# A change to a kernel

A Trainium2 kernel in raw Bass. Each change is traced through the code before it is run; then its result is given, and at the end why.

## The inputs

From the reference program:

~~~python
D_MODEL = 1024
BATCH = 1
SEQ = 1024
DEPTH = 2
DEC_BATCH = 8
DEC_SEQ = 4
PAST_LEN = 4096
PAGE_SIZE = 128
N_HEADS = 8
HEAD_DIM = 64
N_KV_HEADS = 2
GROUP = N_HEADS // N_KV_HEADS
ATTN_W = N_HEADS * HEAD_DIM
KV_W = N_KV_HEADS * HEAD_DIM
CONV_W = D_MODEL - ATTN_W
CONV_K = 3
WINDOW = 128
BLOCK = 128
W_BUF = min(WINDOW, PAST_LEN)
ROPE_THETA = 10000.0
PLE_DIM = 256
EPS = 1e-6
SCALE = HEAD_DIM ** -0.5
NEG = -1e30
IN_W = 2 * ATTN_W + 2 * KV_W + 4 * CONV_W
SPLITS = (ATTN_W, ATTN_W + KV_W, ATTN_W + 2 * KV_W, 2 * ATTN_W + 2 * KV_W,
          2 * ATTN_W + 2 * KV_W + CONV_W, 2 * ATTN_W + 2 * KV_W + 2 * CONV_W,
          2 * ATTN_W + 2 * KV_W + 3 * CONV_W)
kernel_name = "hymba_swa_sink_shortconv_ple_step"
_drawn_inputs = setup_inputs
def setup_inputs(seed: int = 0) -> dict:
    key = jax.random.key(seed)
    ks = jax.random.split(key, 18)
    f32 = jnp.float32
    n = lambda k, s, sc: jax.random.normal(k, s, f32) * sc
    return {
        "x_prompt": n(ks[0], (BATCH, SEQ, D_MODEL), 1.0),
        "x_sample": n(ks[1], (DEC_BATCH, DEC_SEQ, D_MODEL), 1.0),
        "cache_k": n(ks[2], (DEPTH, DEC_BATCH, W_BUF, N_KV_HEADS, HEAD_DIM), 1.0),
        "cache_v": n(ks[3], (DEPTH, DEC_BATCH, W_BUF, N_KV_HEADS, HEAD_DIM), 1.0),
        "state_conv": n(ks[4], (DEPTH, DEC_BATCH, CONV_K - 1, CONV_W), 1.0),
        "p_prompt": n(ks[5], (DEPTH, BATCH, SEQ, PLE_DIM), 1.0),
        "p_sample": n(ks[6], (DEPTH, DEC_BATCH, DEC_SEQ, PLE_DIM), 1.0),
        "g_norm": 1.0 + n(ks[7], (DEPTH, D_MODEL), 0.05),
        "w_in": n(ks[8], (DEPTH, D_MODEL, IN_W), D_MODEL ** -0.5),
        "sinks": n(ks[9], (DEPTH, N_HEADS), 0.5),
        "conv_w": n(ks[10], (DEPTH, CONV_K, CONV_W), CONV_K ** -0.5),
        "w_out": n(ks[11], (DEPTH, D_MODEL, D_MODEL), D_MODEL ** -0.5),
        "w_pg": n(ks[12], (DEPTH, D_MODEL, D_MODEL), D_MODEL ** -0.5),
        "w_pp": n(ks[13], (DEPTH, PLE_DIM, D_MODEL), PLE_DIM ** -0.5),
        "g_final": 1.0 + n(ks[14], (D_MODEL,), 0.05),
    }
def setup_inputs(seed=0):
    import zlib
    import numpy as np
    out = dict(_drawn_inputs(seed))
    spreads = {}
    factors = {'sinks': 8.0}
    for name, (base, spread) in spreads.items():
        noise = np.random.default_rng([zlib.crc32(name.encode()), seed]).standard_normal(out[name].shape)
        drawn = base * np.exp(spread * noise) if base else spread * noise
        out[name] = __import__('jax').numpy.asarray(drawn.astype(out[name].dtype))
    for name, factor in factors.items():
        out[name] = (out[name] * factor).astype(out[name].dtype)
    return out
~~~

## The kernel

This version passes the check below. Parts that the changes do not touch are left out, as marked.

~~~python
from contextlib import ExitStack
import concourse.bass as bass
from concourse import mybir
F32 = mybir.dt.float32
F32R = mybir.dt.float32r
U32 = mybir.dt.uint32
ALU = mybir.AluOpType
ACT = mybir.ActivationFunctionType
AX = mybir.AxisListType
P = 128
NEG = -1e30
EPS = 1e-6
def hybrid_trunk(nc, x_prompt, x_sample, cache_k, cache_v, state_conv, p_prompt, p_sample, g_norm, w_in,
# ... lines 14 to 16 left out
    DEPTH, D = g_norm.shape
    SEQ = x_prompt.shape[1]
    DB, DS, _ = x_sample.shape
    NS = DB * DS
    T = SEQ + NS
    KT = D // P
    NCH = 3
    CH = T // NCH
    NB = SEQ // P
    PLE = p_prompt.shape[3]
    KP = PLE // P
    HD = cache_k.shape[4]
    H = sinks.shape[1]
    G = H // 2
    WB = cache_k.shape[2]
    CW = conv_w.shape[2]
    SCALE = float(HD) ** -0.5
# ... lines 34 to 39 left out
    A_TILES = [("k", 0, C_K)] + [("q", t, C_Q) for t in range(4)] + [("v", 0, C_V)]
# ... lines 41 to 43 left out
    NA = len(A_TILES)
    A_SLOTS, B_SLOTS = NCH * NA, NCH * KT
    GROUPS = A_SLOTS + B_SLOTS + 2 * B_SLOTS
    FT = NA + 2 * KT
    R_TURN, KC_TURN, SC_TURN, QPACK, V_TURN = (6, 2), 9, 10, 17, 19
    PV_AT = 4
    LAST_U = 2 * NB - 1
# ... lines 51 to 53 left out
    X_FIRST, X_INSIDE = 5, {0: {2: 5, 5: 6}, 1: {2: 7, 4: 8}}
# ... lines 55 to 62 left out
    def at_slot(slot, **after):
        return [u for u in range(2 * NB) for d in after.values() if start_of(u) + d == slot]
# ... lines 65 to 82 left out
    def uses(bank, g):
        return (g + 3 - bank) // 4
# ... lines 85 to 88 left out
    NSQ = B_SLOTS - NCH
# ... lines 90 to 92 left out
    with ExitStack() as ctx:
        at = [nc.sbuf_base + (-nc.sbuf_base) % 32]
        def place(name, shape, dtype, offset=None):
            n = 4
            for s in shape[1:]:
                n *= s
            if offset is None:
                offset = at[0]
                at[0] += n + (-n) % 32
            return nc.alloc_sbuf_tensor_at(name, shape, dtype, offset=offset), offset
        act, raw, rot, qps, vsa, kcT, vc, pw = [], [], [], [], [], [], [], []
        rotq = []
        for i in range(2):
            a, off = place(f"act{i}", [P, 2, KT, T], F32R)
            lo = off + KT * T * 4
            act.append(a)
            raw.append(place(f"raw{i}", [P, 4, T], F32, off)[0])
            rot.append(place(f"rot{i}", [P, T], F32, lo)[0])
            rotq.append(place(f"rotq{i}", [P, 4, T], F32, lo + 4 * 4 * T)[0])
            qps.append(place(f"qp{i}", [P, 2, DB, G, DS], F32, lo)[0])
            vsa.append(place(f"vsa{i}", [P, NB // 2, 2, 2, HD], F32R, lo + 4 * T)[0])
            kcT.append(place(f"kcT{i}", [P, DB, P], F32, lo + 4 * T + 4096)[0])
            vc.append(place(f"vc{i}", [P, DB, P], F32, lo + 4 * T + 8192)[0])
# ... lines 116 to 122 stand in the diff
        ws, _ = place("ws", [P, 2, 2, KT + KP, P], F32R)
        kT, off = place("kT", [P, T], F32)
        vsb, _ = place("vsb", [P, NB // 2, 2, 2, HD], F32R)
        vsmp, _ = place("vsmp", [P, P], F32)
        cosT, cos_at = place("cosT", [P, T], F32)
        sinT, _ = place("sinT", [P, T], F32)
        qst, _ = place("qst", [P, 2, G, P], F32R, cos_at)
        kst, _ = place("kst", [P, 2, 2, 2 * P], F32R, cos_at + 2 * G * P * 4)
        pT, _ = place("pT", [P, 2, KP, T], F32R, off)
        rb, _ = place("rb", [P, T], F32)
        up, off = place("up", [P, 2 + SEQ], F32)
        vraw, _ = place("vraw", [P, T], F32, off)
        us, _ = place("us", [P, DB, 2 + DS], F32)
        acc, _ = place("acc", [P, T], F32, off)
        yc, off = place("yc", [P, (NB + 1) * P], F32)
        diag, _ = place("diag", [P, NB + 1, P], F32, off)
        tmp, _ = place("tmp", [P, 2, CH], F32)
        gate, _ = place("gate", [P, 2, CH], F32)
        comb, _ = place("comb", [P, 4, P], F32)
        ptcp, _ = place("ptcp", [P, 2, 4 * P], F32)
        prev_mask, _ = place("prev_mask", [P, P], F32)
        vlast, _ = place("vlast", [P, P], F32)
        ident, _ = place("ident", [P, P], F32)
        ones, _ = place("ones", [P, P], F32)
        dmask, _ = place("dmask", [P, P + NS + G], F32)
        scT, _ = place("scT", [P, 4, 2 * DB], F32)
        utail, _ = place("utail", [P, 4, 2 + NS], F32)
        gT, _ = place("gT", [P, DEPTH + 1, KT], F32)
        cwT, _ = place("cwT", [P, DEPTH, 3, 4], F32)
        sink, _ = place("sink", [P, DEPTH, H], F32)
        sinkd, _ = place("sinkd", [P, DEPTH, 2], F32)
        nsink, _ = place("nsink", [P, DEPTH, H + 2], F32)
        st, _ = place("st", [P, 8, 4], F32)
        nr, _ = place("nr", [P, 7, NB + 1], F32)
        neg, _ = place("neg", [P, 1], F32)
# ... lines 158 to 164 left out
        ytmp = yc[:, 0:T].rearrange("p (c n) -> p c n", c=NCH)
# ... lines 166 to 168 left out
        ring = psum("ring", [P, 4, 512])
        aux = psum("aux", [P, 4, 512])
        pS = aux[:, 0:2, :].rearrange("p a n -> p (a n)")
        pT1 = aux[:, 2, :]
        pO = aux[:, 3, :]
# ... lines 174 to 197 stand in the diff
            ss_done mean_done root_done r_done r_ready r_turned r_rows r_out rb_done
            rot_in0 rot_in1 rot_in2 rot_in3 rot_in4 roped tables_in v_turned v_hi v_taken v_lo kc_in kc_turned kc_taken sc_in sc_turned sc_taken
            vc_in q_packed cur_taken qk_hi qk_lo scores_done scores_taken negm_done exp_done probs_ready inverse_ready
            p_turned pt_taken ph_done pl_done masked pv_done o_shifted o_taken dcache_done dcache_taken
            gate_out sum_ready hi_out mix_split mid_split out_split sig_out sq_out acc_done
            tail_ready tail_turned tail_taken tail_out p_in p_turned2 p_hi p_lo pad_ready
            gf_in y_scaled y_turned y_ready0 y_ready1 y_out cache_out dve_step pool_step""".split()
        S = {n: ctx.enter_context(nc.semaphore(n)) for n in names}
        const_made, consts_in = S["const_made"], S["consts_in"]
        loaded = [S["loaded0"], S["loaded1"]]
        free = [S[f"free{i}"] for i in range(4)]
        y_ready = [S["y_ready0"], S["y_ready1"]]
# ... lines 210 to 212 left out
        def cols(c):
            return slice(c * CH, (c + 1) * CH)
# ... lines 215 to 218 left out
        def _(sp):
            for l in range(DEPTH):
                for f in range(FT):
                    w = l * FT + f
                    s = w % 2
                    if w == 1:
                        for b in range(NB):
                            sp.dma_start(xnat[:, b, :], x_prompt[0, b * P:(b + 1) * P, :]).then_inc(x_in[b], 16)
                        sp.dma_start(xnat[P - NS:P, NB, :], x_sample.rearrange("b s d -> (b s) d")).then_inc(x_in[NB], 16)
# ... lines 228 to 295 left out
                    if f - NA in P_LOADS:
# ... lines 297 to 303 left out
                        if i < 2:
                            sp.dma_start(pn[:], p_prompt[l, 0, i * 4 * P:(i + 1) * 4 * P, :]
                                         .rearrange("(b p) n -> p b n", p=P)).then_inc(S["p_in"], 16)
# ... lines 307 to 319 stand in the diff
        def _(pool):
            pool.memset(ident[:], 0.0).then_inc(S["pool_step"], 1)
            pool.memset(prev_mask[:], 1.0).then_inc(S["pool_step"], 1)
# ... lines 323 to 327 left out
            pool.memset(ones[:], 1.0).then_inc(const_made, 1)
            pool.memset(neg[:], NEG).then_inc(const_made, 1)
            pool.memset(nr[:, 6, NB:NB + 1], 1.0).then_inc(const_made, 1)
            pool.wait_ge(S["g_ready"], 1)
            def mask(l, u):
# ... lines 333 to 335 left out
                for part, ready in enumerate((S["ph_done"], S["pl_done"])):
                    own = slice(4 * part, 4 * part + 4)
                    pool.wait_ge(ready, l * 2 * NB + u + 1)
# ... lines 339 to 348 left out
            for l in range(DEPTH):
                for f in range(FT):
# ... lines 351 to 353 left out
                    if f < NA:
                        for k in range(0, n, 2):
                            part = stage[:, s, k:k + 2, :]
# ... lines 357 to 362 left out
                        rest = nc.gpsimd.tensor_tensor(ws[:, s, 1, k:k + 2, :], stage[:, s, k:k + 2, :],
                                                       ws[:, s, 0, k:k + 2, :].bitcast(F32), ALU.subtract)
                    rest.then_inc(w_lo, 1)
# ... lines 366 to 372 stand in the diff
                for i, (kw, kx) in enumerate(tiles):
                    if inside and i in inside:
                        inside[i]()
                    if waits:
                        pe.wait_ge(*waits(i))
                    for wp, xp in ((0, 0), (0, 1), (1, 0)):
                        mm = nc.tensor.matmul(out, ws[:, w % 2, wp, kw, :], x[:, xp, kx, cs],
                                              start=(i == 0 and wp == 0 and xp == 0), stop=(i == n - 1 and wp == 1))
                mm.then_inc(group_done, 1)
            def scores(l, u):
# ... lines 383 to 388 left out
                for t in range(G):
                    for part in range(2):
                        mm = nc.tensor.matmul(pS4[:, t, keys], qst[:, g, t, :], kst[:, g, part, keys],
                                              start=(part == 0), stop=(part == 1))
                mm.then_inc(S["scores_done"], 1)
            def turn(l, u):
                pe.wait_ge(S["probs_ready"], count(l, u) + 1)
                pe.wait_ge(S["pl_done"], l * 2 * NB + u)
                for t in range(4):
                    mm = nc.tensor.transpose(pT1[:, t * P:(t + 1) * P], combs[u % 2][:, t, :], ident[:])
                mm.then_inc(S["p_turned"], 1)
            def pv(l, u):
# ... lines 401 to 404 left out
                for which in range(1 if b == 0 else 2):
                    for part in range(2):
                        if b == 0:
                            pe.wait_ge(S["pl_done"], l * 2 * NB + u + 1)
                        else:
                            pe.wait_ge(S["masked"], n + (3 if which else part + 1))
# ... lines 411 to 414 left out
            def decode_cache(l):
# ... lines 416 to 424 left out
                mm.then_inc(S["dcache_done"], 1)
            def decode_scores(l, g):
# ... lines 427 to 432 left out
                mm.then_inc(S["scores_done"], 1)
            def decode_turn(l, g):
# ... lines 435 to 439 left out
                mm = nc.tensor.transpose(pT1[0:NS, P:2 * P], flat[:, P:P + NS], ident[:])
                mm.then_inc(S["p_turned"], 1)
            def decode_pv(l, g):
# ... lines 443 to 449 left out
                for i in range(DB):
                    r = slice(i * G * DS, (i + 1) * G * DS)
                    mm = nc.tensor.matmul(pO[rows, r], vc[1 - l % 2][:, i, rows], ptcp[:, 0, r], start=False,
                                          stop=(i == DB - 1), skip_group_check=True)
                mm.then_inc(S["pv_done"], 1)
            def column_sum(col, x, b):
                t0 = b * P if b < NB else LASTB
                return nc.tensor.matmul(pT1[:, col + b:col + b + 1], x[:, t0:t0 + P], ones[:, 0:1], start=True, stop=True)
            def norm_sums(l):
                pe.wait_ge(S["acc_done"], l * NSQ)
# ... lines 460 to 473 stand in the diff
                last = [i for i in range(b) if Y_AT[i] == Y_AT[b]]
                if last:
                    pe.wait_ge(*y_stored(last[-1]))
                elif Y_AT[b] in (1, 2):
                    for i in (2 * Y_AT[b] - 2, 2 * Y_AT[b] - 1):
# ... lines 479 to 485 stand in the diff
            def turn_x(b):
                n = xblock(b)[1]
# ... lines 488 to 490 left out
                for k in range(KT):
                    mm = nc.tensor.transpose(x_turns[b % 3][:, k // 4, (k % 4) * P:(k % 4) * P + n],
                                             xnat[P - n:P, b, k * P:(k + 1) * P], ident[P - n:P, P - n:P])
                mm.then_inc(S["x_turned"], 1)
            def idle_turns(out, n):
                for _ in range(n):
                    nc.tensor.transpose(out, ident[:], ident[:])
# ... lines 498 to 501 left out
            nc.tensor.transpose(ring[:, 1, 0:rows], vlast[0:rows, :], ident[0:rows, 0:rows]).then_inc(S["g_turned"], 1)
            idle_turns(aux[:, 3, 0:P], 8)
            for l in range(DEPTH):
                xa, mx = act[l % 2], act[1 - l % 2]
                m = 1 - l % 2
                g0 = l * GROUPS
                for f in range(NA):
                    w = l * FT + f
                    for c in range(NCH):
                        s = NCH * f + c
                        inside = None
# ... lines 513 to 521 left out
                        waits = None
# ... lines 523 to 565 left out
                        if s == TAILS:
# ... lines 567 to 572 left out
                            mm.then_inc(S["tail_turned"], 1)
                g0 += A_SLOTS
                for f in range(KT):
                    w = l * FT + NA + f
                    pe.wait_ge(w_lo, w + 1)
                    for c in range(NCH):
                        waits = None
                        if f == 0:
                            waits = lambda i, c=c: (S["mix_split"], l * B_SLOTS + NCH * i + c + 1)
                        group(g0 + NCH * f + c, w, mx, [(k, k) for k in (4, 5, 6, 7, 0, 1, 2, 3)], cols(c), waits)
                        if c == 0 and f in P_TURNS:
# ... lines 584 to 590 left out
                            for k in range(KP):
                                for b in range(4 if i < 2 else 1):
                                    n = P if i < 2 else NS
                                    mm = nc.tensor.transpose(pS[:, k * 512 + b * P:k * 512 + b * P + n],
                                                             pn[0:n, b, k * P:(k + 1) * P], ident[0:n, 0:n])
                            mm.then_inc(S["p_turned2"], 1)
                g0 += B_SLOTS
                for s, (f, c) in enumerate(c_order(l)):
                    w = l * FT + NA + KT + f
                    pe.wait_ge(w_lo, w + 1)
# ... lines 601 to 631 stand in the diff
            turn_y(8)
        @block.scalar
        def _(sc):
            def split_weights(w):
                f = w % FT
                n = KT if f < NA + KT else KT + KP
                if f < NA:
                    sc.wait_ge(w_scaled, (w // FT) * NA + f + 1)
                else:
                    sc.wait_ge(loaded[w % 2], loaded_count(w))
                if w >= 2:
# ... lines 643 to 651 stand in the diff
            sc.dma_start(vlast[0:DEPTH * KT, :], g_norm.rearrange("l (k p) -> (l k) p", p=P)).then_inc(S["g_in"], 16)
            sc.wait_ge(const_made, 5)
            nc.scalar.activation(nr[:, 1, 0:1], ones[:, 0:1], ACT.Sqrt)
            sc.wait_ge(S["g_turned"], 1)
            nc.scalar.activation(gT[:, 0:DEPTH, :].rearrange("p l k -> p (l k)"), ring[:, 1, 0:DEPTH * KT], ACT.Copy)\
              .then_inc(S["g_ready"], 1)
            squared = [0]
            def square_x(b):
# ... lines 660 to 663 left out
                nc.scalar.activation(diag[r0:P, 0:KT, :].rearrange("p a n -> p (a n)"), xnat[r0:P, b, :], ACT.Square,
                                     accum_out=nr[r0:P, 6, b:b + 1]).then_inc(S["x_sq"], 1)
            for b in range(NB + 1):
                t0, n = xblock(b)
                sc.wait_ge(S["x_turned"], b + 1)
                src = x_turns[b % 3].rearrange("p a (k n) -> p (a k) n", n=P)[:, :, 0:n]
                nc.scalar.activation(act[0][:, 0, :, t0:t0 + n], src, ACT.Copy).then_inc(S["x_hi"], 1)
                for i in {4: (0,), 5: (1,), 6: (2,)}.get(b, ()):
                    square_x(i)
                if b == 7:
                    split_weights(1)
            def y_root(part):
# ... lines 676 to 685 stand in the diff
                xa, mx = act[l % 2], act[1 - l % 2]
                m = 1 - l % 2
                g0 = l * GROUPS
                for s in range(A_SLOTS):
                    f, c = s // NCH, s % NCH
                    w = l * FT + f
                    kind, j, _ = A_TILES[f]
# ... lines 693 to 696 left out
                    for u in at_slot(s, exps=1):
                        sc.wait_ge(S["negm_done"], 2 * (count(l, u) + 1))
                        cb = combs[u % 2]
                        for t in range(4):
                            nc.scalar.activation(cb[:, t, :], cb[:, t, :], ACT.Exp, bias=st[:, 1, t:t + 1],
                                                 scale=SCALE, accum_out=st[:, 4, t:t + 1]).then_inc(S["exp_done"], 1)
                        nc.scalar.activation(st[:, 3, :], st[:, 2, :], ACT.Exp).then_inc(S["exp_done"], 1)
                    for u in at_slot(s, split=-3):
                        b, gg = u // 2, u % 2
                        own, other = slice(gg * HD, (gg + 1) * HD), slice((1 - gg) * HD, (2 - gg) * HD)
# ... lines 707 to 712 left out
                        nc.scalar.activation(qst[own, gg, :, :], raw[m][own, :, tok], ACT.Copy).then_inc(S["qk_hi"], 1)
                        nc.scalar.activation(kst[own, gg, 0, key], kT[own, tok], ACT.Copy).then_inc(S["qk_hi"], 1)
                        nc.scalar.activation(kst[other, gg, 0, key], kT[own, tok], ACT.Copy).then_inc(S["qk_hi"], 1)
# ... lines 716 to 804 left out
                    if s == TAILS:
                        sc.wait_ge(S["tail_turned"], l + 1)
                        ctail = comb[:].rearrange("p a n -> p (a n)")[0:2 + NS, :]
                        nc.scalar.activation(ctail, pS[0:2 + NS, 0:512], ACT.Copy).then_inc(S["tail_taken"], 1)
                        nc.scalar.activation(ptcp[:, 0, 0:P], pS[:, 512:512 + P], ACT.Copy).then_inc(S["tail_taken"], 1)
# ... lines 810 to 814 left out
                for s in range(B_SLOTS):
# ... lines 816 to 820 left out
                    if c == 0 and f in P_TURNS:
# ... lines 822 to 826 left out
                        nc.scalar.activation(pT[:, 0, :, t0:t0 + n], pS.rearrange("p (k n) -> p k n", k=KP)[:, :, 0:n],
                                             ACT.Copy).then_inc(S["p_hi"], 1)
                g0 += B_SLOTS
                for s, (f, c) in enumerate(c_order(l)):
                    w = l * FT + NA + KT + f
# ... lines 832 to 845 stand in the diff
                        nc.scalar.activation(nr[:, 6, 0:1], ones[:, 0:1], ACT.Sqrt)
                    if l < DEPTH - 1:
                        sums += 1
# ... lines 849 to 868 stand in the diff
            steps = [0]
            def link(ins):
                steps[0] += 1
                ins.then_inc(S["dve_step"], 1)
                ve.wait_ge(S["dve_step"], steps[0])
            def mean(n, sums, bs=slice(0, NB + 1)):
                V.tensor_scalar(nr[:, 0, bs], sums, 1.0 / D, EPS, ALU.mult, ALU.add).then_inc(S["mean_done"], 1)
            def norm_scale(n, bs=slice(0, NB + 1)):
                ve.wait_ge(S["root_done"], n + 1)
                link(V.reciprocal(nr[:, 2, bs], nr[:, 1, bs]))
                link(V.tensor_tensor(nr[:, 3, bs], nr[:, 2, bs], nr[:, 2, bs], ALU.mult))
                link(V.scalar_tensor_tensor(nr[:, 4, bs], nr[:, 3, bs], -0.5, nr[:, 0, bs], ALU.mult, ALU.mult))
                last = V.scalar_tensor_tensor(nr[:, 5, bs], nr[:, 4, bs], 1.5, nr[:, 2, bs], ALU.add, ALU.mult)
                if n < DEPTH:
                    last.then_inc(S["r_ready"], 1)
# ... lines 884 to 892 stand in the diff
                highs[0] += 1
                ve.wait_ge(S["hi_out"], highs[0])
                V.tensor_tensor(dst, tmp[:, s % 2, :], hi.bitcast(F32), ALU.subtract).then_inc(done, 1)
            ve.wait_ge(const_made, 5)
            ve.wait_ge(w_scaled, 1)
            V.tensor_copy(ws[:, 0, 0, 0:KT, :], stage[:, 0, 0:KT, :]).then_inc(w_hi, 1)
            for b in range(NB + 1):
                t0, n = xblock(b)
                ve.wait_ge(S["x_hi"], b + 1)
                src = x_turns[b % 3].rearrange("p a (k n) -> p (a k) n", n=P)[:, :, 0:n]
                V.tensor_tensor(act[0][:, 1, :, t0:t0 + n], src, act[0][:, 0, :, t0:t0 + n].bitcast(F32),
# ... lines 904 to 926 stand in the diff
                m = 1 - l % 2
                g0 = l * GROUPS
                if l:
                    ve.wait_ge(S["ss_done"], l)
                    mean(l, pT1[:, 0:NB + 1])
# ... lines 932 to 944 left out
                def behind(s):
# ... lines 946 to 949 left out
                    kind, j, _ = A_TILES[(s - 1) // NCH]
# ... lines 951 to 954 left out
                    elif kind == "gc":
                        ve.wait_ge(S["gate_out"], gates(l, kind, j, c))
                        link(V.tensor_tensor(ytmp[:, c, :], ytmp[:, c, :], gt, ALU.mult))
                    elif kind == "ga":
                        ve.wait_ge(S["gate_out"], gates(l, kind, j, c))
                        ve.wait_ge(S["o_taken"], owned(l, c))
                        V.tensor_tensor(tmp[:, s % 2, :], gt, raw[m][:, j, cols(c)], ALU.mult).then_inc(S["sum_ready"], 1)
# ... lines 962 to 1017 left out
                def take_o(l, u):
                    b, gg = u // 2, u % 2
                    own = slice(gg * HD, (gg + 1) * HD)
                    ve.wait_ge(S["o_shifted"], l * 2 * NB + u + 1)
                    V.tensor_tensor(raw[m][own, :, b * P:(b + 1) * P], pO[own, :].rearrange("p (t n) -> p t n", t=4),
                                    ot[own, :].rearrange("p (t n) -> p t n", t=4), ALU.add).then_inc(S["o_taken"], 1)
                for s in range(A_SLOTS):
# ... lines 1025 to 1058 left out
                    if s in ROPES:
# ... lines 1060 to 1064 left out
                        for h in range(g0 + NCH * i, g0 + NCH * i + NCH):
                            ve.wait_ge(free[h % 4], uses(h % 4, h + 1))
                        link(V.tensor_tensor(x, x, cosT[:], ALU.mult))
                        V.tensor_tensor(x, x, turned, ALU.add).then_inc(S["roped"], 1)
                    if s == QPACK:
                        ve.wait_ge(S["roped"], 5 * (l + 1))
                        link(V.memset(qps[m][:], 0.0))
                        for gg in range(2):
                            own = slice(gg * HD, (gg + 1) * HD)
# ... lines 1074 to 1076 left out
                    if s == V_TURN:
                        src = pS.rearrange("p (b g d) -> p b g d", g=2, d=HD)
# ... lines 1079 to 1085 left out
                    for gg in decode_at(s, 3):
                        ve.wait_ge(S["p_turned"], l * NU + gg + 1)
                        V.tensor_copy(ptcp[:, 0, 0:P], pT1[:, 0:P]).then_inc(S["pt_taken"], 1)
                        V.tensor_copy(ptcp[0:NS, 1, 0:P], pT1[0:NS, P:2 * P]).then_inc(S["pt_taken"], 1)
                    for gg in decode_at(s, 1):
                        decode_scores_of(l, gg)
# ... lines 1092 to 1097 stand in the diff
                        link(V.tensor_tensor(up[:, 2 + c * CH:2 + c * CH + n], t[:, 0:n], ytmp[:, c, 0:n], ALU.mult))
                        w3 = [cwT[:, l, i, j:j + 1] for i in range(3)]
                        link(V.tensor_scalar(ytmp[:, c, 0:n], up[:, c * CH:c * CH + n], w3[0], None, ALU.mult))
                        for i in (1, 2):
                            link(V.scalar_tensor_tensor(ytmp[:, c, 0:n], up[:, c * CH + i:c * CH + i + n], w3[i],
                                                        ytmp[:, c, 0:n], ALU.mult, ALU.add))
                    if kind == "gc":
                        if c == 0:
# ... lines 1106 to 1113 left out
                            ys = ytmp[:, z, n:CH].rearrange("p (b s) -> p b s", s=DS)
                            link(V.tensor_scalar(ys, us[:, :, 0:DS], w3[0], None, ALU.mult))
                            for i in (1, 2):
                                link(V.scalar_tensor_tensor(ys, us[:, :, i:i + DS], w3[i], ys, ALU.mult, ALU.add))
                            link(V.tensor_copy(utail[:, j, 0:2], up[:, SEQ:SEQ + 2]))
# ... lines 1119 to 1127 stand in the diff
                behind(A_SLOTS + 1)
                ve.wait_ge(S["mix_split"], (l + 1) * B_SLOTS)
                g0 += A_SLOTS
                for s in range(B_SLOTS):
                    f, c = s // NCH, s % NCH
# ... lines 1133 to 1136 left out
                    V.tensor_tensor(t, bank(g), xa[:, 0, f, cols(c)].bitcast(F32), ALU.add).then_inc(free[g % 4], 1)
                    ve.wait_ge(free[g % 4], uses(g % 4, g + 1))
                    V.tensor_tensor(t, t, xa[:, 1, f, cols(c)].bitcast(F32), ALU.add).then_inc(S["sum_ready"], 1)
                    if c == 0 and f in P_TURNS:
# ... lines 1141 to 1143 left out
                        V.tensor_tensor(pT[:, 1, :, t0:t0 + n], pS.rearrange("p (k n) -> p k n", k=KP)[:, :, 0:n],
                                        pT[:, 0, :, t0:t0 + n].bitcast(F32), ALU.subtract).then_inc(S["p_lo"], 1)
                low(xa, KT - 1, NCH - 1, B_SLOTS - 1, S["mid_split"])
                g0 += B_SLOTS
                for s, (f, c) in enumerate(c_order(l)):
                    if s:
                        if l < DEPTH - 1:
# ... lines 1151 to 1180 stand in the diff
    import numpy as np
    inv = (10000.0 ** (-np.arange(0, head_dim, 2) / head_dim)).astype(np.float32)
    pos = np.concatenate([np.arange(seq), np.tile(past + np.arange(steps), batch)]).astype(np.float32)
# ... lines 1184 to 1220 left out
~~~

## The check

Each version is built for the chip and then run in the instruction-level simulator with its race detector on. The run must end, and the outputs must be finite and agree with the reference within bounds. A version can fail by a data race, a semaphore race, a deadlock, NaN or inf, wrong values, a read of memory that it has not written, or a refusal by the build. The simulator fills memory that was never written with NaN and refuses most reads of bytes that still belong to an earlier tile. The race detector takes semaphore waits and drains, with what follows from them, as order. Queue order serves between TensorE's matmuls and transposes, except in the row-tile case below; on another engine it does not order a compute instruction's write after an earlier compute instruction's read, whatever the distance. It also counts as data races, when nothing orders them, two engines on one PSUM bank and 32-partition quadrant, reads included; two matmuls from different row tiles of one tiling mode into one bank and quadrant; and two Pool instructions in which different Q7 cores both read or both write the same 16 partitions, the cores being counted from each operand's start partition. A wait on an engine's compute instruction covers its earlier compute instructions. Most reads of SBUF or PSUM bytes last written under another tensor's name are refused, padding included.

## Change 1, to the kernel above

~~~diff
--- before.py
+++ after.py
@@ -116,7 +116,7 @@
             pw.append(place(f"pw{i}", [P, 2, 8, P], F32R, lo + 4 * T + 4096)[0])
             if i == 0:
                 xfin, _ = place("xfin", [P, KT, T], F32, off)
-                ynat, _ = place("ynat", [P, 5, D], F32, lo)
+                ynat, _ = place("ynat", [P, 6, D], F32, lo)
             else:
                 xnat, _ = place("xnat", [P, NB + 1, D], F32, off)
         stage, _ = place("stage", [P, 2, KT + KP, P], F32)
@@ -174,24 +174,39 @@
         x_turns = [aux[:, 0:2, :], aux[:, 2:4, :], ring[:, 2:4, :]]
         y_turns = [pS] + [ring[:, i:i + 2, :].rearrange("p a n -> p (a n)") for i in (0, 2)]
         y_turns.append(aux[:, 2:4, :].rearrange("p a n -> p (a n)"))
-        PARTS = ((0, 5), (5, NB + 1))
-        REST = 2 * (NB + 1)
-        Y_OF = ((0, 2, 5, 7), (1, 3, 4, 6, 8))
-        Y_AT = (0, 3, 0, 3, 1, 2, 0, 1, 3)
+        PARTS = ((0, 6), (6, NB + 1))
+        Y_CUTS = (0, 3 * P, 6 * P, T)
+        HALF = D // 2
+        Y_OF = (((0, 0), (2, 0), (7, 0), (7, 1), (8, 1)),
+                ((1, 0), (3, 0), (4, 0), (4, 1), (5, 0), (5, 1), (6, 0), (6, 1), (8, 0)))
+        Y_OUT = ((0, 0), (1, 0), (2, 0), (3, 0), (4, 0), (4, 1), (5, 0), (5, 1),
+                 (6, 0), (7, 0), (6, 1), (7, 1), (8, 0), (8, 1))
+        Y_AT = (0, 3, 0, 3, 0, 1, 2, 0, 3)
         Y_INSIDE = {3: 2, 4: 3}
         LAST = [(6, 0), (6, 1), (7, 0), (7, 1), (6, 2), (7, 2)]
         def c_order(l):
             order = [(s // NCH, s % NCH) for s in range(B_SLOTS)]
             return order if l < DEPTH - 1 else order[:-len(LAST)] + LAST
+        def added(l, f, c):
+            return l * NSQ + [x for x in c_order(l) if x[0]].index((f, c)) + 1
+        def c_cols(l, c):
+            return slice(Y_CUTS[c], Y_CUTS[c + 1]) if l == DEPTH - 1 else slice(c * CH, (c + 1) * CH)
+        def c_pair(l, pair, s, n):
+            return pair[l == DEPTH - 1][:, s % 2, 0:n]
         def y_slots(part):
             return B_SLOTS - len(LAST) + LAST.index((KT - 1, part + 1)) + 1
         def y_part(b):
             return [p for p, (a, z) in enumerate(PARTS) if a <= b < z][0]
         def y_of(b):
             return ynat[:, b, :] if b < PARTS[0][1] else xnat[:, b, :]
-        def y_stored(b):
-            e = 0 if b in Y_OF[0] else 1
-            return y_ready[e], Y_OF[e].index(b) + 1
+        def y_half(b, h):
+            return slice(0, D) if b < 4 else slice(h * HALF, (h + 1) * HALF)
+        def y_stored(b, h=None):
+            h = (b >= 4) if h is None else h
+            e = 0 if (b, h) in Y_OF[0] else 1
+            return y_ready[e], Y_OF[e].index((b, h)) + 1
+        tmps = tmp, kT[:, 0:6 * P].rearrange("p (a n) -> p a n", a=2)
+        gates_of = gate, rb[:, 0:6 * P].rearrange("p (a n) -> p a n", a=2)
         pS4 = pS.rearrange("p (h n) -> p h n", h=4)
         names = """const_made g_in g_turned g_ready consts_in x_turned x_hi x_sq x_lo
             loaded0 loaded1 w_scaled w_hi w_lo w_used group_done free0 free1 free2 free3
@@ -307,13 +322,15 @@
                         else:
                             sp.dma_start(pn[0:NS, 0, :], p_sample[l].rearrange("b s n -> (b s) n"))\
                               .then_inc(S["p_in"], 16)
-            for b in range(NB + 1):
-                sp.wait_ge(*y_stored(b))
+            for b, h in Y_OUT:
+                sp.wait_ge(*y_stored(b, h))
+                part = y_half(b, h)
                 if b < NB:
-                    sp.dma_start(y_prompt[0, b * P:(b + 1) * P, :], y_of(b)).then_inc(S["y_out"], 16)
+                    sp.dma_start(y_prompt[0, b * P:(b + 1) * P, part], y_of(b)[:, part]).then_inc(S["y_out"], 16)
                 else:
-                    sp.dma_start(y_sample.rearrange("b s d -> (b s) d"), xnat[P - NS:P, b, :]).then_inc(S["y_out"], 16)
-            sp.wait_ge(S["y_out"], 16 * (NB + 1))
+                    sp.dma_start(y_sample.rearrange("b s d -> (b s) d")[:, part], xnat[P - NS:P, b, part])\
+                      .then_inc(S["y_out"], 16)
+            sp.wait_ge(S["y_out"], 16 * len(Y_OUT))
             sp.wait_ge(S["cache_out"], 16 * 2 * DEPTH)
             sp.wait_ge(S["tail_out"], 16 * NTAIL * DEPTH)
         @block.gpsimd
@@ -366,7 +383,7 @@
         @block.tensor
         def _(pe):
             def group(g, w, x, tiles, cs, waits=None, inside=None):
-                out = ring[:, g % 4, 0:CH]
+                out = ring[:, g % 4, 0:cs.stop - cs.start]
                 if g >= 4:
                     pe.wait_ge(free[g % 4], g // 4)
                 n = len(tiles)
@@ -460,14 +477,9 @@
                 for b in range(NB + 1):
                     mm = column_sum(0, acc, b)
                 mm.then_inc(S["ss_done"], 1)
-            def early_sum(part, b):
-                pe.wait_ge(S["acc_done"], (DEPTH - 1) * NSQ + (KT - 3) * NCH + part + 2)
-                column_sum(0, acc, b)
-            def last_sum(part, b):
-                pe.wait_ge(S["sq_out"], (DEPTH - 1) * B_SLOTS + y_slots(part))
-                mm = column_sum(REST, yc, b)
-                if b == PARTS[part][1] - 1:
-                    mm.then_inc(S["ss_done"], 1)
+            def square_sum(b, ready):
+                pe.wait_ge(S["acc_done"], ready)
+                return column_sum(0, acc, b)
             def turn_y(b):
                 t0 = b * P if b < NB else LASTB
                 pe.wait_ge(S["y_scaled"], y_slots(y_part(b)))
@@ -479,7 +491,8 @@
                         pe.wait_ge(free[i], uses(i, DEPTH * GROUPS))
                 for k in range(KT):
                     mm = nc.tensor.transpose(y_turns[Y_AT[b]][:, k * P:(k + 1) * P], xfin[:, k, t0:t0 + P], ident[:])
-                mm.then_inc(S["y_turned"], 1)
+                    if k % 4 == 3:
+                        mm.then_inc(S["y_turned"], 1)
             def turn_r(l):
                 pe.wait_ge(S["r_ready"], l + 1)
                 nc.tensor.transpose(pO[0:NB + 1, 0:P], nr[:, 5, :], ident[:]).then_inc(S["r_turned"], 1)
@@ -601,31 +614,31 @@
                     if s == 0:
                         pe.wait_ge(S["p_hi"], 3 * (l + 1))
                         pe.wait_ge(S["p_lo"], 3 * (l + 1))
-                    group(g0 + 2 * s, w, pT, [(KT + k, k) for k in range(KP)], cols(c))
+                    cc = c_cols(l, c)
+                    group(g0 + 2 * s, w, pT, [(KT + k, k) for k in range(KP)], cc)
                     waits = None
                     if f == 0:
-                        waits = lambda i, c=c: (S["mid_split"], l * B_SLOTS + NCH * i + c + 1)
+                        reach = (cc.stop - 1) // CH
+                        waits = lambda i, z=reach: (S["mid_split"], l * B_SLOTS + NCH * i + z + 1)
                     inside = None
                     if l == DEPTH - 1 and s == B_SLOTS - 2:
-                        inside = {b + 2: (lambda b=b: early_sum(0, b)) for b in range(*PARTS[0])}
+                        inside = {KT - 1: lambda: square_sum(0, added(DEPTH - 1, KT - 1, 1))}
                     if l == DEPTH - 1 and s == B_SLOTS - 1:
                         pe.wait_ge(S["mean_done"], DEPTH + 1)
                         turn_y(1)
                         inside = {i: (lambda b=b: turn_y(b)) for i, b in Y_INSIDE.items()}
-                    group(g0 + 2 * s + 1, w, xa, [(k, k) for k in range(KT)], cols(c), waits, inside)
+                    group(g0 + 2 * s + 1, w, xa, [(k, k) for k in range(KT)], cc, waits, inside)
                     if l == DEPTH - 1 and s == B_SLOTS - 2:
-                        for b in range(*PARTS[0]):
-                            last_sum(0, b)
+                        for b in range(1, PARTS[0][1]):
+                            mm = square_sum(b, added(l, KT - 1, 1))
+                        mm.then_inc(S["ss_done"], 1)
                         turn_y(0)
             turn_y(4)
+            turn_y(5)
             pe.wait_ge(*y_stored(3))
             for b in range(*PARTS[1]):
-                early_sum(1, b)
-            pe.wait_ge(*y_stored(2))
-            idle_turns(pS[:, 0:P], 8)
-            for b in range(*PARTS[1]):
-                last_sum(1, b)
-            turn_y(5)
+                mm = square_sum(b, added(DEPTH - 1, KT - 1, NCH - 1))
+            mm.then_inc(S["ss_done"], 1)
             turn_y(6)
             turn_y(7)
             pe.wait_ge(S["mean_done"], DEPTH + 2)
@@ -643,9 +656,9 @@
                     sc.wait_ge(group_done, last_group(w - 2) + 1)
                     sc.wait_ge(w_lo, w - 1)
                 nc.scalar.activation(ws[:, w % 2, 0, 0:n, :], stage[:, w % 2, 0:n, :], ACT.Copy).then_inc(w_hi, 1)
-            def bank(g):
+            def bank(g, n=CH):
                 sc.wait_ge(group_done, g + 1)
-                return ring[:, g % 4, 0:CH]
+                return ring[:, g % 4, 0:n]
             def high(dst, s, ready):
                 sc.wait_ge(*ready)
                 nc.scalar.activation(dst, tmp[:, s % 2, :], ACT.Copy).then_inc(S["hi_out"], 1)
@@ -676,10 +689,11 @@
                 bs = slice(*PARTS[part])
                 sc.wait_ge(S["mean_done"], DEPTH + 1 + part)
                 nc.scalar.activation(nr[:, 1, bs], nr[:, 0, bs], ACT.Sqrt).then_inc(S["root_done"], 1)
-            def y_evict(b):
-                sc.wait_ge(S["y_turned"], b + 1)
+            def y_evict(b, h=0):
+                part = y_half(b, h)
+                sc.wait_ge(S["y_turned"], 2 * b + (part.stop // HALF))
                 sc.wait_ge(S["r_done"], 1 + y_part(b))
-                nc.scalar.activation(y_of(b), y_turns[Y_AT[b]], ACT.Copy, scale=nr[:, 5, b:b + 1])\
+                nc.scalar.activation(y_of(b)[:, part], y_turns[Y_AT[b]][:, part], ACT.Copy, scale=nr[:, 5, b:b + 1])\
                   .then_inc(y_ready[1], 1)
             sums = 0
             for l in range(DEPTH):
@@ -832,14 +846,16 @@
                     if c == 0 and w + 1 < DEPTH * FT:
                         split_weights(w + 1)
                     g = g0 + 2 * s + 1
+                    cc = c_cols(l, c)
+                    n = cc.stop - cc.start
                     if l == DEPTH - 1 and s == B_SLOTS - 1:
                         y_evict(1)
                         nc.scalar.activation(nr[:, 6, 1:2], ones[:, 0:1], ACT.Sigmoid)
                         y_evict(3)
-                    src = bank(g)
+                    src = bank(g, n)
                     if s >= 2:
                         sc.wait_ge(free[(g - 5) % 4], uses((g - 5) % 4, g - 4))
-                    nc.scalar.activation(gate[:, s % 2, :], src, ACT.Sigmoid).then_inc(free[g % 4], 1)
+                    nc.scalar.activation(c_pair(l, gates_of, s, n), src, ACT.Sigmoid).then_inc(free[g % 4], 1)
                     if l == DEPTH - 1 and s == B_SLOTS - 2:
                         y_root(0)
                     if l == DEPTH - 1 and s == B_SLOTS - 1:
@@ -849,20 +865,26 @@
                         high(mx[:, 0, f, cols(c)], s, (S["sum_ready"], sums))
                         last = tmp[:, s % 2, :]
                     else:
+                        if s == B_SLOTS - 1:
+                            for b, h in ((4, 0), (4, 1), (5, 0)):
+                                y_evict(b, h)
                         sc.wait_ge(S["out_split"], l * B_SLOTS + s + 1)
-                        last = xfin[:, f, cols(c)]
-                    if f >= 2:
-                        sc.wait_ge(S["acc_done"], l * NSQ + NCH * (f - 2) + c + 1)
-                    nc.scalar.activation(acc[:, cols(c)] if f == 0 else ytmp[:, c, :], last, ACT.Square)\
-                      .then_inc(S["sq_out"], 1)
+                        last = xfin[:, f, cc]
+                    if l == DEPTH - 1 and s == B_SLOTS - 1:
+                        sc.wait_ge(S["sq_out"], (l + 1) * B_SLOTS)
+                    else:
+                        if f >= 2:
+                            sc.wait_ge(S["acc_done"], added(l, f - 1, c))
+                        nc.scalar.activation(acc[:, cc] if f == 0 else yc[:, cc], last, ACT.Square).then_inc(S["sq_out"], 1)
                     if l == DEPTH - 1:
                         if s == 0:
                             sc.wait_ge(S["gf_in"], 16)
                         nc.scalar.activation(last, last, ACT.Copy, scale=gT[:, DEPTH, f:f + 1]).then_inc(S["y_scaled"], 1)
-            y_evict(4)
+            nc.scalar.activation(nr[:, 6, 0:1], ones[:, 0:1], ACT.Sqrt)
+            y_evict(5, 1)
             y_root(1)
-            for b in (6, 8):
-                y_evict(b)
+            for b, h in ((6, 0), (6, 1), (8, 0)):
+                y_evict(b, h)
         @block.vector
         def _(ve):
             V = nc.vector
@@ -884,9 +906,9 @@
                 else:
                     last.then_inc(S["r_done"], 1)
                     ve.wait_ge(S["r_done"], n - DEPTH + 1)
-            def bank(g):
+            def bank(g, n=CH):
                 ve.wait_ge(group_done, g + 1)
-                return ring[:, g % 4, 0:CH]
+                return ring[:, g % 4, 0:n]
             highs = [0]
             def low(x, t, c, s, done):
                 dst, hi = x[:, 1, t, cols(c)], x[:, 0, t, cols(c)]
@@ -904,23 +926,22 @@
                                 ALU.subtract).then_inc(S["x_lo"], 1)
             def add_squares(l, s):
                 f, c = c_order(l)[s]
-                if l == DEPTH - 1 and f == KT - 1:
-                    return
+                cc = c_cols(l, c)
                 ve.wait_ge(S["sq_out"], l * B_SLOTS + s + 1)
                 if f == 0:
                     return
                 if f >= 2:
-                    ve.wait_ge(S["acc_done"], l * NSQ + NCH * (f - 2) + c + 1)
-                V.tensor_tensor(acc[:, cols(c)], acc[:, cols(c)], ytmp[:, c, :], ALU.add).then_inc(S["acc_done"], 1)
-            def scale_y(b):
-                ve.wait_ge(S["y_turned"], b + 1)
-                V.tensor_scalar(y_of(b), y_turns[Y_AT[b]], nr[:, 5, b:b + 1], None, ALU.mult).then_inc(y_ready[0], 1)
+                    ve.wait_ge(S["acc_done"], added(l, f - 1, c))
+                V.tensor_tensor(acc[:, cc], acc[:, cc], yc[:, cc], ALU.add).then_inc(S["acc_done"], 1)
+            def scale_y(b, h=0):
+                part = y_half(b, h)
+                ve.wait_ge(S["y_turned"], 2 * b + (part.stop // HALF))
+                V.tensor_scalar(y_of(b)[:, part], y_turns[Y_AT[b]][:, part], nr[:, 5, b:b + 1], None, ALU.mult)\
+                 .then_inc(y_ready[0], 1)
             def y_norm(part):
                 bs = slice(*PARTS[part])
                 ve.wait_ge(S["ss_done"], DEPTH + part)
-                link(V.tensor_scalar(nr[:, 4, bs], pT1[:, bs], 1.0 / D, EPS, ALU.mult, ALU.add))
-                V.scalar_tensor_tensor(nr[:, 0, bs], pT1[:, REST + bs.start:REST + bs.stop], 1.0 / D, nr[:, 4, bs],
-                                       ALU.mult, ALU.add).then_inc(S["mean_done"], 1)
+                mean(DEPTH + part, pT1[:, bs], bs)
                 norm_scale(DEPTH + part, bs)
             for l in range(DEPTH):
                 xa, mx = act[l % 2], act[1 - l % 2]
@@ -1092,6 +1113,10 @@
                     for u in at_slot(s, split=-3):
                         split_low(l, u)
                     if kind == "hc":
+                        for u in at_slot(s, o=7):
+                            if u not in last:
+                                take_o(l, u)
+                    if kind == "hc":
                         ve.wait_ge(fr, uses(g % 4, g + 1))
                         ve.wait_ge(free[(g - NCH) % 4], uses((g - NCH) % 4, g - NCH + 1))
                         n = min(CH, SEQ - c * CH)
@@ -1119,9 +1144,10 @@
                             V.tensor_copy(utail[:, j, 2:2 + NS].rearrange("p (b s) -> p b s", s=DS),
                                           us[:, :, 2:2 + DS]).then_inc(S["tail_ready"], 1)
                         link(V.tensor_tensor(ytmp[:, c, :], ytmp[:, c, :], r, ALU.mult))
-                    for u in at_slot(s, o=7):
-                        if u not in last:
-                            take_o(l, u)
+                    if kind != "hc":
+                        for u in at_slot(s, o=7):
+                            if u not in last:
+                                take_o(l, u)
                     for u in at_slot(s, scores=0):
                         scores_of(l, u)
                 behind(A_SLOTS)
@@ -1151,30 +1177,36 @@
                             low(mx, (s - 1) // NCH, (s - 1) % NCH, s - 1, S["out_split"])
                         add_squares(l, s - 1)
                     g = g0 + 2 * s
-                    t = tmp[:, s % 2, :]
-                    x = xfin[:, f, cols(c)]
+                    cc = c_cols(l, c)
+                    n = cc.stop - cc.start
+                    t = c_pair(l, tmps, s, n)
+                    x = xfin[:, f, cc]
                     if l == DEPTH - 1:
-                        link(V.tensor_tensor(x, xa[:, 0, f, cols(c)].bitcast(F32), xa[:, 1, f, cols(c)].bitcast(F32), ALU.add))
+                        link(V.tensor_tensor(x, xa[:, 0, f, cc].bitcast(F32), xa[:, 1, f, cc].bitcast(F32), ALU.add))
                     if l == DEPTH - 1 and s == B_SLOTS - 1:
                         scale_y(2)
-                    src = bank(g)
+                    src = bank(g, n)
                     ve.wait_ge(free[(g + 1) % 4], uses((g + 1) % 4, g + 2))
-                    V.tensor_tensor(t, src, gate[:, s % 2, :], ALU.mult).then_inc(free[g % 4], 1)
+                    V.tensor_tensor(t, src, c_pair(l, gates_of, s, n), ALU.mult).then_inc(free[g % 4], 1)
                     ve.wait_ge(free[g % 4], uses(g % 4, g + 1))
                     if l < DEPTH - 1:
-                        link(V.tensor_tensor(t, t, xa[:, 0, f, cols(c)].bitcast(F32), ALU.add))
-                        V.tensor_tensor(t, t, xa[:, 1, f, cols(c)].bitcast(F32), ALU.add).then_inc(S["sum_ready"], 1)
+                        link(V.tensor_tensor(t, t, xa[:, 0, f, cc].bitcast(F32), ALU.add))
+                        V.tensor_tensor(t, t, xa[:, 1, f, cc].bitcast(F32), ALU.add).then_inc(S["sum_ready"], 1)
                     else:
                         V.tensor_tensor(x, x, t, ALU.add).then_inc(S["out_split"], 1)
                         if s == B_SLOTS - 2:
                             y_norm(0)
                             scale_y(0)
+                        if s == B_SLOTS - 1:
+                            ve.wait_ge(S["out_split"], (l + 1) * B_SLOTS)
+                            ve.wait_ge(S["acc_done"], added(l, KT - 2, c))
+                            V.tensor_tensor(yc[:, cc], x, x, ALU.mult).then_inc(S["sq_out"], 1)
                 if l < DEPTH - 1:
                     low(mx, KT - 1, NCH - 1, B_SLOTS - 1, S["out_split"])
                 add_squares(l, B_SLOTS - 1)
             y_norm(1)
-            for b in (5, 7):
-                scale_y(b)
+            for b, h in ((7, 0), (7, 1), (8, 1)):
+                scale_y(b, h)
 _INS = ["x_prompt", "x_sample", "cache_k", "cache_v", "state_conv", "p_prompt", "p_sample", "g_norm", "w_in",
         "sinks", "conv_w", "w_out", "w_pg", "w_pp", "g_final"]
 def _constants(seq, batch, steps, past, head_dim, group, window):
~~~

### Trace

1. The hunks in order.
 - `ynat` grows from 5 to 6 rows of D.
 - `PARTS`, `Y_CUTS`, `Y_OF`, `Y_OUT`, `Y_AT` and the helpers `added`, `c_cols`, `c_pair`, `y_half`, `y_stored` change. `tmps` and `gates_of` add views of `kT` and `rb`.
 - The SP stores go out per (block, half), counted by `len(Y_OUT)`.
 - `group` takes its width from `cs`.
 - `early_sum` and `last_sum` become `square_sum`.
 - `turn_y` increments `y_turned` twice per block.
 - The PE loop of the last phase uses `cc` columns and a `reach` in its `mid_split` wait.
 - ScalarE: `bank(g, n)`, `y_evict` by halves, the sigmoid into `c_pair(l, gates_of, s, n)`, squares into `yc`, and the last square left to VectorE.
 - VectorE: `add_squares` on `yc`, `scale_y` by halves, `y_norm` through `mean`, and `take_o` moved earlier for "hc".
 - The VectorE loop of the last phase uses `t = c_pair(l, tmps, s, n)`, and its last slot writes `yc` itself.

2. Sizes. T = 1056, CH = 352, NCH = 3, KT = 8, B_SLOTS = 24, NSQ = 21. `Y_CUTS = (0, 384, 768, 1056)`, so widths are 384, 384 and 288, each below the 512 fp32 of one PSUM bank. `ynat` needs 6*4096 = 24576 bytes from `lo`, and the low half of `act0` has 8*1056*4 = 33792. That closes.

3. The counts. `Y_OF[0]` has 5 entries and `Y_OF[1]` has 9, together the 14 of `Y_OUT`. VectorE issues `scale_y(2)`, `scale_y(0)`, then (7,0), (7,1), (8,1). `scale_y(2)` sits at the start of s = 23, but `scale_y(0)` sits in s = 22, so the order is 0, 2, 7, 7, 8, as in `Y_OF[0]`. ScalarE issues 1, 3, (4,0), (4,1), (5,0), (5,1), (6,0), (6,1), (8,0), as in `Y_OF[1]`. The counts agree.

4. `y_turned`. The turn order is 0, 1, 2, 3, 4, 5, 6, 7, 8: `turn_y(0)` ends s = 22, `turn_y(1)` stands in s = 23 between its two groups, and `Y_INSIDE` gives blocks 2 and 3. Two increments per block give 2b+1 for half 0 and 2b+2 for half 1. `2 * b + (part.stop // HALF)` with HALF = 512 is 2b+2 for a whole block, 2b+1 for half 0 and 2b+2 for half 1. This closes.

5. The new scratch views. The line is `tmps = tmp, kT[:, 0:6 * P].rearrange("p (a n) -> p a n", a=2)`, and `c_pair` returns `pair[l == DEPTH - 1][:, s % 2, 0:n]`. In the last layer an even slot therefore uses `kT[:, 0:n]` and an odd slot `kT[:, 384:384+n]`. `rb` likewise serves the gates. Who else owns those bytes in this phase? For `rb`, its own `place` call gives it its own offset and no printed overlay takes that offset.

6. For `kT` the layout lines are `kT, off = place("kT", [P, T], F32)`, then `vsb, _`, `vsmp, _`, `cosT, cos_at`, `sinT, _`, `qst, _`, `kst, _`, then `pT, _ = place("pT", [P, 2, KP, T], F32R, off)`. None of the lines between assigns `off`, so `pT` starts at `kT`'s first byte. It spans 2*2*1056*4 = 16896 bytes. `kT` covers its first 4224 bytes, which are exactly `pT[:, 0, 0, :]`: the high part, k = 0. So `kT[:, 0:768]` is `pT[:, 0, 0, 0:768]`.

7. Is `pT` still live then? It is filled in the B phase, by `nc.scalar.activation(pT[:, 0, :, t0:t0 + n], ...)` and VectorE's `pT[:, 1, ...]`. In the last phase every slot runs `group(g0 + 2 * s, w, pT, [(KT + k, k) for k in range(KP)], cc)`, whose matmuls take `x[:, xp, kx, cs]` with xp = 0 and kx = 0. All eight values of f read the same `pT` columns, and nothing refills `pT` between slots. It is live to the end.

8. First trips at l = 1.
 - s = 0 (f = 0, c = 0): PE reads `pT[:, 0, 0, 0:384]`. VectorE waits `group_done` at g0+1 and the gate, then runs `V.tensor_tensor(t, src, c_pair(...), ALU.mult)` into `kT[:, 0:384]`. Those bytes now belong to `kT`.
 - s = 1 (c = 1): PE reads columns 384:768, still whole, and VectorE then overwrites `kT[:, 384:768]`.
 - s = 2 (c = 2): PE reads 768:1056, which is untouched.
 - s = 3 (f = 1, c = 0): PE reads `pT[:, 0, 0, 0:384]` again. Its group g0+6 shares a bank with g0+2, so it waits for that bank's free, which VectorE's s = 1 write increments.

9. Is that s = 3 read ordered after the s = 0 write? The s = 1 increment covers VectorE's earlier instructions, so yes, on every schedule. The matmul reads bytes last written under the name `kT`, holding the gated product and not the prompt's rows. The check refuses such a read. Were it allowed, the values would be wrong for f = 1 to 7.

10. Is there a race as well? VectorE at s = 2 writes `kT[:, 0:288]` after group g0+4 and the sigmoid of g0+5, while PE may already run g0+6 on the same columns. Nothing printed orders that write against the read. The read comes first as a rule: PE goes from g0+5 straight to g0+6, while VectorE still needs the sigmoid. By then it has already met foreign bytes, so the race is the second fault.

11. The remaining places.
 - The `reach` wait: c = 0 ends at 383, giving column chunk 1; c = 1 ends at 767, giving chunk 2; c = 2 gives chunk 2. The `mid_split` count then covers the columns read.
 - `added(l, f - 1, c)` counts in `c_order`, the order in which VectorE adds, so the last layer's reordered slots are matched.
 - `yc` has 1152 columns, enough for 1056.
 - The "hc" `take_o` precedes waits it does not feed in the printed lines; lines around it are left out and are not judged.

12. Forecast: the certain fault met first is the s = 3 matmul of the last layer's final phase, reading `pT` over bytes that `tmps` made `kT`'s. A data race on the same bytes and wrong values follow behind it. The run is expected to stop on a read of another tensor's data.

Verdict before the run: it reads memory that it has not written, or goes out of bounds (chance of passing: 4 in 100).

### Result

The version read memory that it had not written, or went out of bounds.

~~~text
RuntimeError: Attempt to read data for sbuf tensor pT_79 (id: 36) accessed memory that's potentially conflicting with
  - kT_72 (line 102, 
~~~

## Trying a fix

Steps 5 to 9 found this fault. The message's tensors, pT_79 (id: 36) and kT_72 (line 102, where the text is cut), are the two overlaid names of step 6: `tmps` writes through `kT` while the `pT` matmuls of later slots still need those bytes.

~~~diff
--- before.py
+++ after.py
@@ -118,4 +118,5 @@
                 xfin, _ = place("xfin", [P, KT, T], F32, off)
                 ynat, _ = place("ynat", [P, 6, D], F32, lo)
+                tfin, _ = place("tfin", [P, 2, 3 * P], F32, lo + 6 * D * 4)
             else:
                 xnat, _ = place("xnat", [P, NB + 1, D], F32, off)
@@ -206,5 +207,5 @@
             e = 0 if (b, h) in Y_OF[0] else 1
             return y_ready[e], Y_OF[e].index((b, h)) + 1
-        tmps = tmp, kT[:, 0:6 * P].rearrange("p (a n) -> p a n", a=2)
+        tmps = tmp, tfin
         gates_of = gate, rb[:, 0:6 * P].rearrange("p (a n) -> p a n", a=2)
         pS4 = pS.rearrange("p (h n) -> p h n", h=4)
~~~

`tfin` takes 3072 bytes from `lo` + 24576 in `act0`, ending at 27648 of 33792, behind `ynat` and clear of `xfin`, so the SBUF total stays. That half is last read by the B groups of l = 1, for which VectorE has waited; reuse of `tfin` two slots later is covered by the `sq_out` wait. `pT` stays whole. The risk is a second fault hidden so far, in the halved evictions, the moved `take_o` or left-out lines. Chance of passing: 80 in 100.

The patched version failed with a data race.

~~~text
RaceCondition: Single-core race (core 0)
WRITE(nr_105) without proper synchronization with prior op WRITE(nr_105) which is Activation instruction #993, but this WRITE is only synchronized with Activation instructions through #992.
Prior Instruction I-11609 : ACT Activation out=[dt.float32@nr_105_set+54:[[63, 128], [1, 1]]] in=[dt.float32@ones_95_set:[[128, 128], [1, 1]], 0, 1, 0] func=ActivationFunctionType.Sqrt 
Current Instruction I-11622 : ACT Activation out=[dt.float32@nr_105_set+54:[[63, 128], [1, 1]]] in=[dt.float32@ones_95_set:[[128, 128], [1, 1]], 0, 1, 0] func=ActivationFunctionType.Sqrt 
  Fi
~~~

### A second try, on top of the first

The run shows the first fault gone; the race it hid now shows. I-11609 and I-11622 are both ScalarE `nc.scalar.activation(nr[:, 6, 0:1], ones[:, 0:1], ACT.Sqrt)`: offset 54 is 6*9 in `nr`, whose rows hold NB + 1 = 9 words. The first stands in the last phase under `s == B_SLOTS - 1`, the second is the line that the change adds behind the loop. Nothing waits on the first, #993, so order reaches only #992, and ScalarE's queue order does not serve. The message is cut after "Fi". A repair has to order the two writes, part their targets or drop one. Between them ScalarE now runs only Copy, since the change gives the last square to VectorE, and by the Trainium skill's "ScalarE: Activation LUTs" copy sits in every table set. The added line is therefore the redundant one and goes; the first still prepares Sqrt for `y_root(1)`.

~~~diff
--- before.py
+++ after.py
@@ -882,5 +882,4 @@
                             sc.wait_ge(S["gf_in"], 16)
                         nc.scalar.activation(last, last, ACT.Copy, scale=gT[:, DEPTH, f:f + 1]).then_inc(S["y_scaled"], 1)
-            nc.scalar.activation(nr[:, 6, 0:1], ones[:, 0:1], ACT.Sqrt)
             y_evict(5, 1)
             y_root(1)
~~~

With the added line gone, no second write to `nr[:, 6, 0:1]` follows the one in slot 23. The dropped instruction carries no increment and its result is read by nothing printed, so no count or value moves. `mean_done`, `root_done`, the `y_ready` counts and the PSUM banks of the late turns close when recounted. What stays open is a further fault that the race stopped short of, in the tail after the loop. Chance of passing: 85 in 100.

The patched version passed the check.

The run confirms that the two faults are gone: scratch is now off `pT`, and `nr[:, 6, 0:1]` has lost the unordered rewrite. The patched version was not run on a chip. The patch cures both and adds no wait. It gives up the late Sqrt and the use of `kT` as scratch, and keeps the rest of the change. Both Sqrt writes put the same value into a word that nothing printed reads afterwards, so by the printed code the race on `nr` is one that the check reports, not one that changes an output. In the second try, "Nothing waits on the first" is too broad: SP's waits for ScalarE's later evictions cover #993, but, as the message shows, no order from them reached ScalarE before its second write. The `rb` view stays; `rb` has its own offset. No hunk was tested alone.

## Why change 1 failed

The rule that decides the first fault is the check's: most reads of bytes last written under another tensor's name are refused, a matmul's among them. In the version before the change the same placement was harmless in the printed last phase, which used `tmp` and wrote nothing to `kT`. A chip would be harmed too (not run): by the code, matmuls would take gated products instead of the per-layer input.

The rule for the second fault is that two writes of one word by ScalarE need an order that semaphore waits or drains supply, even where both write the same value. Before the change, the printed last phase held only one write to that word.

The trace in hindsight. The forecast was right about the first stop. Step 6 decided it, by noticing that `off` is not reassigned between `kT` and `pT`; steps 7 and 8 showed `pT` live and gave s = 3. The message confirms the pair, not the slot.

The trace missed the second fault: its ScalarE item in step 1 leaves out the Sqrt line added behind the loop, and step 11 does not take it up.

Step 3 opens with "VectorE issues `scale_y(2)`, `scale_y(0)`" and itself corrects this to 0, then 2. The race of step 10 was not shown by the run; "The read comes first as a rule" is a guess on timing, and "PE goes from g0+5 straight to g0+6" leaves out PE's waits on `w_lo` and on the bank's free (step 8). The patched version does not have that race, since `tfin` shares no bytes with `pT`. Step 11 left the "hc" `take_o` unjudged because of lines left out.

To carry over. When a change reuses an old tensor as scratch, find every tensor whose bytes overlap it, following which line last set the offset variable, and check whether any is still read afterwards before it is written anew. Then trace every line the change adds, even one whose result nothing reads: its write still needs an order after earlier writes of the same word.
